# A change to a kernel

A Trainium2 kernel in Tile. Each change is traced through the code before it is run; then its result is given, and at the end why.

## The inputs

From the reference program:

~~~python
D_MODEL = 1024
BATCH = 1
SEQ = 1024
DEPTH = 1
DEC_BATCH = 8
DEC_SEQ = 8
PAST_LEN = 2048
PAGE_SIZE = 128
N_MEM = 256
MLA_HEADS = 8
QK_NOPE = 64
QK_ROPE = 32
V_HEAD = 64
Q_LORA = 256
KV_LORA = 128
MLA_W = MLA_HEADS * V_HEAD
MLA_SCALE = (QK_NOPE + QK_ROPE) ** -0.5
ROPE_BASE = 10000.0
RWKV_HEADS = 4
RWKV_N = 64
RWKV_W = RWKV_HEADS * RWKV_N
DECAY_LORA = 64
AAA_LORA = 64
SHIFT_COLS = 3 * RWKV_W + DECAY_LORA + AAA_LORA
GN_EPS = 64e-5
X_HEADS = 4
X_HEAD_DIM = 64
X_W = X_HEADS * X_HEAD_DIM
X_SCALE = X_HEAD_DIM ** -0.5
MIX_W = MLA_W + RWKV_W + X_W
IN_SPLITS = (Q_LORA, KV_LORA, QK_ROPE, MLA_W, SHIFT_COLS, RWKV_W, X_W, X_W)
IN_COLS = Q_LORA + KV_LORA + QK_ROPE + MLA_W + SHIFT_COLS + RWKV_W + X_W + X_W
Q_BLOCK = 128
RMS_EPS = 1e-6
NEG_INF = -1e30
kernel_name = 'hymba_mla_rwkv7_memory_decoder_step'
~~~

The reference program's inputs, by name, type and shape:

~~~text
x_prompt: float32 [1, 1024, 1024]
x_sample: float32 [8, 8, 1024]
mem_prompt: float32 [1, 256, 1024]
cache_ckv: float32 [1, 160, 128, 128]
cache_kpe: float32 [1, 160, 128, 32]
page_table: int32 [8, 16]
state_wkv: float32 [1, 8, 4, 64, 64]
state_shift: float32 [1, 8, 896]
cache_mem_k: float32 [1, 8, 256, 4, 64]
cache_mem_v: float32 [1, 8, 256, 4, 64]
ln_g: float32 [1, 1024]
w_in: float32 [1, 1024, 2592]
q_norm_g: float32 [1, 256]
kv_norm_g: float32 [1, 128]
w_uq: float32 [1, 256, 8, 96]
w_uk: float32 [1, 128, 8, 64]
w_uv: float32 [1, 128, 8, 64]
shift_mu: float32 [1, 896]
w0: float32 [1, 256]
w_up: float32 [1, 64, 256]
a0: float32 [1, 256]
a_up: float32 [1, 64, 256]
k_k: float32 [1, 256]
k_a: float32 [1, 256]
r_k: float32 [1, 4, 64]
lnx_g: float32 [1, 256]
lnx_b: float32 [1, 256]
mem_norm_g: float32 [1, 1024]
w_mem_kv: float32 [1, 1024, 2, 4, 64]
w_out: float32 [1, 1024, 1024]
final_g: float32 [1024]
~~~

## The kernel

This version passes the check below. Parts that the changes do not touch are left out, as marked.

~~~python
from contextlib import ExitStack
import numpy as np
import concourse.bass as bass
import concourse.tile as tile
from concourse import mybir
from concourse.bass import ds
F32 = mybir.dt.float32
F32R = mybir.dt.float32r
BF16 = mybir.dt.bfloat16
I32 = mybir.dt.int32
AF = mybir.ActivationFunctionType
ALU = mybir.AluOpType
AX = mybir.AxisListType
PSUM = bass.MemoryType.PSUM
P = 128
D = 1024
SEQ = 1024
NS = 64
NT = SEQ + NS
DB, DT = 8, 8
KT = D // P
N_MEM = 256
PAST = 2048
PAGES = 16
RMS_EPS = 1e-6
GN_EPS = 64e-5
MLA_SCALE = 96.0 ** -0.5
NEG = -1e30
CH = [(0, 368), (368, 728), (728, 1088)]
E05 = float(np.exp(-0.5))
O_CQ, O_CKV, O_KR, O_GM, O_Z, O_GR, O_QX, O_GX = 0, 256, 384, 416, 928, 1824, 2080, 2336
def consts():
# ... lines 33 to 37 left out
    pos = np.concatenate([np.arange(SEQ), PAST + np.tile(np.arange(DT), DB)]).astype(f)
# ... lines 39 to 42 left out
    sc = f(MLA_SCALE)
    nope = np.full((64, NT), sc, f)
    pe = np.concatenate([c2.T, s2.T], 0) * sc
    c["cs"] = np.stack([np.concatenate([nope, pe], 0), np.concatenate([pe, nope], 0)], 0)
    rc = np.zeros((9 * P, 64), f)
    rc[:NT, :32], rc[:NT, 32:] = c2, s2
    c["ropek"] = rc.reshape(9, P, 64).transpose(1, 0, 2)
    sel = np.zeros((P, 2, 32), f)
# ... lines 51 to 94 left out
    c["smask"] = sm
    return {k: np.ascontiguousarray(v.astype(f)) for k, v in c.items()}
def layouts(a):
    A = {k: np.asarray(v) for k, v in a.items()}
    o = {}
    x = np.concatenate([A["x_prompt"][0], A["x_sample"].reshape(NS, D)], 0)
    o["xn"] = x
    o["xT"] = x.T.reshape(KT, P, NT)
    w = A["w_in"][0]
    def mt(c0, n):
        return w[:, c0:c0 + n * P].reshape(KT, P, n, P).transpose(2, 1, 0, 3)
    o["wz"], o["wgr"], o["wqx"] = mt(O_Z, 7), mt(O_GR, 2), mt(O_QX, 2)
    o["wg"] = np.concatenate([mt(O_GM, 4), mt(O_GX, 2)], 0)
    o["wnat"] = w[:, :O_GM].reshape(KT, P, O_GM).transpose(1, 0, 2)
    o["lng"] = A["ln_g"][0].reshape(KT, P).T
    o["mng"] = A["mem_norm_g"][0].reshape(KT, P).T
    o["mem"] = A["mem_prompt"][0]
    o["memT"] = A["mem_prompt"][0].T.reshape(KT, P, N_MEM)
    o["wmem"] = A["w_mem_kv"][0].reshape(KT, P, 512)
    o["qng"] = A["q_norm_g"][0].reshape(2, P).T
# ... lines 115 to 127 left out
    o["wa"] = np.concatenate([A["w_up"][0], A["a_up"][0]], 0)
    hv = lambda n: A[n].reshape(2, P).T
    o["hv"] = np.stack([hv(n) for n in ("w0", "a0", "k_k", "k_a", "r_k", "lnx_g", "lnx_b")], 1)
    o["sshT"] = A["state_shift"][0].reshape(DB, 7, P).transpose(2, 1, 0)
# ... lines 132 to 140 left out
    o["fg"] = np.broadcast_to(A["final_g"][None], (P, D))
    return {k: np.ascontiguousarray(v) for k, v in o.items()}
OUTS = [
    ("y_prompt", (1, SEQ, D)), ("y_sample", (DB, DT, D)),
# ... lines 145 to 148 left out
class K:
    pass
def mm3(nc, out, lh, ll, rh, rl, start, stop):
    nc.tensor.matmul(out, lhsT=lh, rhs=rh, start=start, stop=False)
    nc.tensor.matmul(out, lhsT=lh, rhs=rl, start=False, stop=False)
    nc.tensor.matmul(out, lhsT=ll, rhs=rh, start=False, stop=stop)
def build(tc, A, dbg=None, upto=99):
    nc = tc.nc
    g = K()
    with ExitStack() as ctx:
        per = ctx.enter_context(tc.tile_pool(name="per", bufs=1))
        g.ident = per.tile([P, P], F32, name="ident")
        g.gate_d = tc.dram_tile([8, P, NT], F32, name="gate_d")
        g.mix_d = tc.dram_tile([8, P, NT], F32, name="mix_d")
        g.zm_d = tc.dram_tile([7, P, NT], F32, name="zm_d")
        g.lat_d = tc.dram_tile([4, P, SEQ], F32, name="lat_d")
        g.kr_d = tc.dram_tile([5, P, 2, 4, P], F32, name="kr_d")
        g.rw_d = tc.dram_tile([5, P, 6, 256], F32, name="rw_d")
        g.mix_s = per.tile([P, 4, NS], F32, name="mix_s")
        g.qxs = per.tile([P, 2, NS], F32, name="qxs")
        g.cqs = per.tile([P, 2, NS], F32, name="cqs")
        g.cks = per.tile([P, NS], F32, name="cks")
        g.ckn = per.tile([NS, P], F32, name="ckn")
        g.kps = per.tile([32, NS], F32, name="kps")
        g.dC = per.tile([P, 2, 24], F32, name="dC")
        g.nn = per.tile([P, 2, 17], F32, name="nn")
        rsb, rps = phase_a(tc, A, g)
        phase_b(tc, A, g)
        rps.release()
        rsb.release()
        phase_c(tc, A, g)
def phase_a(tc, A, g):
    nc = tc.nc
    ident = g.ident
    with ExitStack() as ctx:
        sp = ctx.enter_context(tc.tile_pool(name="p1", bufs=1))
        zp = sp
        pm = ctx.enter_context(tc.tile_pool(name="p1ps", bufs=1, space=PSUM))
        mm = lambda: pm.tile([P, 512], F32, name="mm", tag="mm", bufs=5)
        def right(name):
            q = tc.alloc_tile_pool(name=name, bufs=1, side="right")
            v = tc.alloc_tile_pool(name=name + "ps", bufs=1, side="right", space=PSUM)
            return q, v, lambda: v.tile([P, 512], F32, name="ax", tag="ax", bufs=3)
        def drop(q, v):
            v.release()
            q.release()
        np_, nps, pt = right("nat")
        lng = sp.tile([P, KT], F32, name="lng")
        nc.sync.dma_start(out=lng, in_=A["lng"])
        xh = sp.tile([P, KT, NT], F32R, name="xh")
        xl = sp.tile([P, KT, NT], F32R, name="xl")
        ss = sp.tile([P, 9], F32, name="ss")
        inv = sp.tile([P, 9], F32, name="inv")
        rep = sp.tile([P, NT], F32, name="rep")
        nc.vector.memset(ss, 1.0)
        wr = {}
        def wload(key, src):
            t = sp.tile([P, KT, P], F32, name="wr", tag="wr", bufs=2)
            nc.sync.dma_start(out=t, in_=src)
            wr[key] = t
        order = ([("qx", j, "wqx", j) for j in range(2)] + [("g", j, "wg", j) for j in (4, 5)]
                 + [("z", j, "wz", j) for j in range(7)] + [("g", 6 + j, "wgr", j) for j in range(2)]
                 + [("g", j, "wg", j) for j in range(4)])
        mpow = sp.tile([P, 1], F32, name="mpow")
        nc.vector.memset(mpow, -0.5)
        eps = sp.tile([P, 1], F32, name="eps")
        nc.vector.memset(eps, RMS_EPS)
        def rsqrt(out, ssum, n, cols):
            nc.gpsimd.tensor_scalar(out=out, in0=ssum, scalar1=1.0 / n, scalar2=RMS_EPS, op0=ALU.mult, op1=ALU.add)
            nc.gpsimd.tensor_tensor(out=out, in0=out, in1=mpow.broadcast_to([P, cols]), op=ALU.pow)
        TT = [(0, 2), (3, 5), (6, 8)]
        for ci, (a, b) in enumerate(CH):
            for k in range(KT):
                xs = np_.tile([P, 368], F32, name="xs", tag="xs", bufs=4)
                nc.sync.dma_start(out=xs[:, :b - a], in_=A["xT"][k, :, a:b])
                nc.scalar.activation(out=xh[:, k, a:b], in_=xs[:, :b - a], func=AF.Copy, scale=lng[:, k:k + 1])
                nc.vector.scalar_tensor_tensor(out=xl[:, k, a:b], in0=xs[:, :b - a], scalar=lng[:, k:k + 1],
                                               in1=xh[:, k, a:b].bitcast(F32), op0=ALU.mult, op1=ALU.subtract)
            if ci == 0:
                nc.sync.dma_start(out=ident, in_=A["ident"])
                nw = nat_weights(nc, A, np_)
            t0, t1 = TT[ci]
            for t in range(t0, t1 + 1):
                n = P if t < 8 else NS
                xn = np_.tile([P, D], F32, name="xn", tag="xn", bufs=1)
                nc.sync.dma_start(out=xn[:n], in_=A["xn"][t * P:t * P + n])
# ... lines 235 to 237 left out
            for t in range(t0, t1 + 1):
                bc = np_.tile([P, P], F32, name="bc", tag="bc", bufs=2)
                nc.gpsimd.tensor_copy(out=bc, in_=inv[:, t:t + 1].broadcast_to([P, P]))
                nc.tensor.transpose(ps[:, (t - t0) * P:(t - t0 + 1) * P], bc, ident)
            w = min(NT - t0 * P, (t1 + 1 - t0) * P)
            nc.scalar.copy(out=rep[:, t0 * P:t0 * P + w], in_=ps[:, :w])
        natural(tc, A, g, np_, mm, pt, xh, xl, inv, rsqrt, nw)
        drop(np_, nps)
        mu = sp.tile([P, 7], F32, name="mu")
        nc.sync.dma_start(out=mu, in_=A["mu"])
        omu = sp.tile([P, 7], F32, name="omu")
        nc.vector.tensor_scalar(out=omu, in0=mu, scalar1=-1.0, scalar2=1.0, op0=ALU.mult, op1=ALU.add)
        ssh = sp.tile([P, 7, 8], F32, name="ssh")
        nc.sync.dma_start(out=ssh, in_=A["sshT"])
        shc = sp.tile([P, 7, 9], F32, name="shc")
        def split_w(key, scale):
            raw = wr.pop(key)
            wh = sp.tile([P, KT, P], F32R, name="wh", tag="wh", bufs=2)
            wl = sp.tile([P, KT, P], F32R, name="wl", tag="wl", bufs=2)
            if scale == 1.0:
                nc.gpsimd.tensor_copy(out=wh, in_=raw)
                nc.vector.tensor_tensor(out=wl, in0=raw, in1=wh.bitcast(F32), op=ALU.subtract)
            else:
                nc.scalar.mul(out=wh, in_=raw, mul=scale)
                nc.vector.scalar_tensor_tensor(out=wl, in0=raw, scalar=scale, in1=wh.bitcast(F32),
                                               op0=ALU.mult, op1=ALU.subtract)
            return wh, wl
        def mtile(i):
            kind, j, src, sj = order[i]
            if i not in wr:
                wload(i, A[src][sj])
            if i + 1 < len(order):
                wload(i + 1, A[order[i + 1][2]][order[i + 1][3]])
            wh, wl = split_w(i, {"z": 1.0, "qx": 0.125}.get(kind, 0.5))
            if kind == "z":
                zt = zp.tile([P, 1 + SEQ + 72], F32, name="zt", tag="zt", bufs=2)
                zs = zt[:, 1 + SEQ:].rearrange("p (b n) -> p b n", n=9)
                nc.gpsimd.memset(zt[:, 0:1], 0.0)
                nc.gpsimd.tensor_copy(out=zs[:, :, 0], in_=ssh[:, j])
            for (a, b) in CH:
                ps = mm()
                for k in range(KT):
                    mm3(nc, ps[:, :b - a], wh[:, k], wl[:, k], xh[:, k, a:b], xl[:, k, a:b], k == 0, k == KT - 1)
                pb = min(b, SEQ)
                if kind == "z":
                    nc.vector.tensor_tensor(out=zt[:, 1 + a:1 + pb], in0=ps[:, :pb - a], in1=rep[:, a:pb], op=ALU.mult)
                    if b > SEQ:
                        nc.vector.tensor_tensor(
                            out=zs[:, :, 1:9], in0=ps[:, SEQ - a:b - a].rearrange("p (b n) -> p b n", n=8),
                            in1=rep[:, SEQ:NT].rearrange("p (b n) -> p b n", n=8), op=ALU.mult)
                elif kind == "qx":
                    nc.vector.tensor_tensor(out=g.qx[:, j, a:b], in0=ps[:, :b - a], in1=rep[:, a:b], op=ALU.mult)
                else:
                    g2 = zp.tile([P, 368], F32, name="g2", tag="g2", bufs=2)
                    nc.vector.tensor_tensor(out=g2[:, :b - a], in0=ps[:, :b - a], in1=rep[:, a:b], op=ALU.mult)
                    th = zp.tile([P, 368], F32, name="th", tag="th", bufs=2)
                    nc.scalar.activation(out=th[:, :b - a], in_=g2[:, :b - a], func=AF.Tanh)
                    gs = zp.tile([P, 368], F32, name="gs", tag="gs", bufs=2)
                    dst = gs[:, :b - a]
                    nc.vector.scalar_tensor_tensor(out=dst, in0=th[:, :b - a], scalar=1.0, in1=g2[:, :b - a],
                                                   op0=ALU.add, op1=ALU.mult)
                    nc.sync.dma_start(out=g.gate_d[j, :, a:b], in_=dst)
            if kind == "z":
                nc.gpsimd.tensor_copy(out=shc[:, j, 0:1], in_=zt[:, SEQ:SEQ + 1])
                nc.gpsimd.tensor_copy(out=shc[:, j, 1:9], in_=zs[:, :, 8])
                zm = zp.tile([P, NT + 8], F32, name="zm", tag="zm", bufs=2)
                nc.scalar.activation(out=zm, in_=zt[:, 0:NT + 8], func=AF.Copy, scale=mu[:, j:j + 1])
                nc.vector.scalar_tensor_tensor(out=zm, in0=zt[:, 1:NT + 9], scalar=omu[:, j:j + 1], in1=zm,
                                               op0=ALU.mult, op1=ALU.add)
                nc.sync.dma_start(out=g.zm_d[j, :, 0:SEQ], in_=zm[:, 0:SEQ])
                nc.sync.dma_start(out=g.zm_d[j, :, SEQ:NT].rearrange("p (b n) -> p b n", n=8),
                                  in_=zm[:, SEQ:].rearrange("p (b n) -> p b n", n=9)[:, :, 1:9])
        q, v, bank = right("mem")
        g.qx = q.tile([P, 2, NT], F32, name="qx")
        for i in range(4):
            mtile(i)
        nc.gpsimd.tensor_copy(out=g.qxs, in_=g.qx[:, :, SEQ:NT])
        kv, bdh, bdl = mem_kv(tc, A, g, q, bank)
        mem_prompt(tc, A, g, q, bank, kv, bdh, bdl)
        for i in range(4, 8):
            mtile(i)
        drop(q, v)
        q, v, bank = right("smp")
        mla_sample(tc, A, g, q, bank)
        mem_sample(tc, A, g, q, bank)
        for i in range(8, 13):
            mtile(i)
        drop(q, v)
        q, v, bank = right("ew")
        sh = q.tile([9, 7 * P], F32, name="sh")
        for a, b in ((0, 4), (4, 7)):
            ps = bank()
            for j in range(a, b):
                nc.tensor.transpose(ps[0:9, (j - a) * P:(j - a + 1) * P], shc[:, j], ident)
            nc.scalar.copy(out=sh[:, a * P:b * P], in_=ps[0:9, :(b - a) * P])
        nc.sync.dma_start(out=A["shift_p"].rearrange("a b c -> (a b) c"), in_=sh[0:1])
        nc.sync.dma_start(out=A["shift_s"].rearrange("a b c -> (a b) c"), in_=sh[1:9])
        r = rwkv_vectors(tc, A, q)
        for s in (0, 1, 2, 3, None):
            rwkv_features(tc, A, g, r, q, bank, s)
        drop(q, v)
        mtile(13)
        q, v, _ = right("rw")
        rwkv_setup(tc, A, g, q)
        for s in list(range(8)) + [None]:
            rwkv_seg(tc, A, g, q, v, s)
        for i in range(14, len(order)):
            mtile(i)
    return q, v
def nat_weights(nc, A, sp):
    W = O_GM
    nh = sp.tile([P, KT, W], F32R, name="nh")
    nl = sp.tile([P, KT, W], F32R, name="nl")
    for k in range(KT):
        r = sp.tile([P, W], F32, name="nr", tag="nr", bufs=1)
        nc.sync.dma_start(out=r, in_=A["wnat"][:, k])
        nc.gpsimd.tensor_copy(out=nh[:, k], in_=r)
        nc.vector.tensor_tensor(out=nl[:, k], in0=r, in1=nh[:, k].bitcast(F32), op=ALU.subtract)
    return nh, nl
def natural(tc, A, g, sp, mm, pt, xh, xl, inv, rsqrt, nw):
    nc = tc.nc
    ident = g.ident
    W = O_GM
    nh, nl = nw
    kvg = sp.tile([P, P], F32, name="kvg")
    nc.sync.dma_start(out=kvg, in_=A["kvg"])
    qng = sp.tile([P, 2], F32, name="qng")
    nc.sync.dma_start(out=qng, in_=A["qng"])
    rk = sp.tile([P, 9, 64], F32, name="rk")
    nc.sync.dma_start(out=rk, in_=A["ropek"])
    for t in range(9):
        n = P if t < 8 else NS
        c = slice(t * P, t * P + n)
        ps = mm()
        for k in range(KT):
            mm3(nc, ps[:n, :W], xh[:, k, c], xl[:, k, c], nh[:, k], nl[:, k], k == 0, k == KT - 1)
        nt = sp.tile([P, W], F32, name="nt", tag="nt", bufs=2)
        nc.scalar.activation(out=nt[:n], in_=ps[:n, :W], func=AF.Copy, scale=inv[:n, t:t + 1])
        jk = sp.tile([P, 256], F32, name="jk", tag="jk", bufs=2)
        s2 = sp.tile([P, 2], F32, name="s2", tag="s2", bufs=3)
# ... lines 378 to 383 left out
        cn = sp.tile([P, 256 + 128 + 128], F32, name="cn", tag="cn", bufs=2)
# ... lines 385 to 388 left out
        t1 = sp.tile([P, 32], F32, name="t1", tag="t1", bufs=2)
        nc.gpsimd.tensor_tensor(out=t1[:n, 0:16], in0=nt[:n, 400:416], in1=rk[:n, t, 32:48], op=ALU.mult)
        nc.gpsimd.tensor_tensor(out=t1[:n, 16:32], in0=nt[:n, 384:400], in1=rk[:n, t, 48:64], op=ALU.mult)
        t2 = sp.tile([P, 32], F32, name="t2", tag="t2", bufs=2)
# ... lines 393 to 399 left out
        if t < 8:
            nc.sync.dma_start(out=A["ckv_p"][0, 0, c], in_=cn[:, 256:384])
            nc.sync.dma_start(out=A["kpe_p"][0, 0, c], in_=cn[:, 384:416])
            lt = sp.tile([P, 4, P], F32, name="lt", tag="lt", bufs=2)
# ... lines 404 to 415 left out
def rwkv_vectors(tc, A, sp):
    nc = tc.nc
    r = K()
    hv = sp.tile([P, 7, 2], F32, name="hv")
    nc.sync.dma_start(out=hv, in_=A["hv"])
    r.wa = sp.tile([P, 256], F32, name="wa")
    nc.sync.dma_start(out=r.wa, in_=A["wa"])
    r.ones = sp.tile([P, 1], F32, name="rones")
    nc.vector.memset(r.ones, 1.0)
    r.scan = sp.tile([P, 512], BF16, name="rscan")
    nc.vector.memset(r.scan, 1.0)
    nc.vector.memset(r.scan.rearrange("p (a b) -> p a b", b=64)[:, :, 0:1], 0.0)
    r.scan8 = sp.tile([P, 128], BF16, name="rscan8")
    nc.vector.memset(r.scan8, 1.0)
    nc.vector.memset(r.scan8.rearrange("p (a b) -> p a b", b=8)[:, :, 0:1], 0.0)
    c = sp.tile([P, 8, 2], F32, name="rwc")
    r.c = c
    W0, A0, KK, KA, RK, LG, LB = range(7)
    sc = lambda o, i, a, b: nc.vector.tensor_scalar(out=c[:, o], in0=hv[:, i], scalar1=a, scalar2=b, op0=ALU.mult,
                                                    op1=ALU.add)
    sc(0, W0, 0.5, 0.0)
    sc(1, A0, 0.5, 0.0)
    sc(2, KA, 0.5, 0.0)
    sc(3, KA, -0.5, 1.0)
    sc(4, KK, -0.5, 0.0)
    r.kk = hv[:, KK]
    blk = sp.tile([P, P], F32, name="rblk")
    nc.sync.dma_start(out=blk, in_=A["blk"])
    r.blk = sp.tile([P, 2, P], F32, name="rblk2")
    for hp in range(2):
        nc.vector.tensor_scalar_mul(r.blk[:, hp], blk, hv[:, RK, hp:hp + 1])
    return r
def rwkv_features(tc, A, g, r, sp, bank, s):
    nc = tc.nc
    smp = s is None
    N = 64 if smp else 256
    L = 8 if smp else 64
    nch = N // 64
    T = lambda shape, tag, bufs=1, dt=F32: sp.tile(shape, dt, name="r_" + tag, tag=tag, bufs=bufs)
    ga = lambda t, n: t.rearrange("p (a n) -> p a n", n=n)
    H = (slice(0, 64), slice(64, 128))
    t0 = SEQ if smp else s * N
# ... lines 458 to 467 left out
    for hp in range(2):
# ... lines 469 to 481 left out
    for hp in range(2):
# ... lines 483 to 490 left out
    for hp in range(2):
# ... lines 492 to 501 left out
    KR = T([P, 2, 4, 128], "KR", 2)[:, :, :nch]
    for hp in range(2):
# ... lines 504 to 522 left out
    for hp in range(2):
# ... lines 524 to 526 left out
def rwkv_setup(tc, A, g, sp):
    nc = tc.nc
    r = K()
    g.rw = r
    for n, shp in (("maskA", [P, 2, 2, 64]), ("maskC", [P, 2, 64]), ("bm", [P, 6]), ("delta", [P, 2, 2, 16]),
                   ("eye2", [P, 64]), ("tb", [P, 8]), ("hv", [P, 7, 2])):
        t = sp.tile(shp, F32, name="c_" + n)
        nc.sync.dma_start(out=t, in_=A[n])
        setattr(r, n, t)
    r.lg, r.lb = r.hv[:, 5], r.hv[:, 6]
    r.mh = sp.tile([P, 1], F32, name="rmh")
    nc.vector.memset(r.mh, -0.5)
    r.S = None
def rwkv_seg(tc, A, g, sp, ps, s):
# ... lines 541 to 545 left out
    N = 64 * nch
    n2 = 2 * nch
    mi = 1 if smp else 0
    T = lambda shape, tag, bufs=1, dt=F32: sp.tile(shape, dt, name="r_" + tag, tag=tag, bufs=bufs)
    bank = lambda: ps.tile([P, 512], F32, name="rwps", tag="rw", bufs=2)
    ga = lambda t, n: t.rearrange("p (a n) -> p a n", n=n)
    H = (slice(0, 64), slice(64, 128))
    HP = [(hp, ch) for hp in range(2) for ch in range(nch)]
    i, c0, t0 = (4, 0, 0) if smp else (s // 2, 2 * (s % 2), 128 * (s % 2))
    tok = SEQ if smp else s * N
    KR = T([P, 2, 2, 128], "KR", 2)[:, :, :nch]
# ... lines 557 to 564 left out
    cc = 16 if smp else 2 * s
    nn = lambda hp, ch: g.nn[:, hp, cc + ch:cc + ch + 1]
    AK = T([P, 4, 128], "AK", 2)[:, :n2]
    ub = T([P, 4, 64], "ub", 2)[:, :n2]
    nat = T([P, 4, 384], "nat", 2)[:, :n2]
    p1, p2 = ga(bank(), 128), ga(bank(), 128)
    for c, (hp, ch) in enumerate(HP):
# ... lines 572 to 574 left out
    for c, (hp, ch) in enumerate(HP):
# ... lines 576 to 578 left out
    for c, (hp, ch) in enumerate(HP):
# ... lines 580 to 585 left out
    F = T([P, 4, 32], "F")
# ... lines 587 to 595 left out
    NA = T([P, 544], "NA")
# ... lines 597 to 616 left out
    for b0 in range(0, n2, 2):
# ... lines 618 to 624 left out
        nc.scalar.copy(out=nat[:, b0:b0 + 2, 64:320], in_=pt)
    prodt = lambda n: ga(bank()[:, :n * n2], n)
    pv = prodt(64)
    for c in range(n2):
# ... lines 629 to 635 left out
    Z = T([P, 4, 64], "Z", 2)[:, :n2]
    nc.scalar.copy(out=Z, in_=pz)
    def prod(lhs, rhs):
        p = prodt(64)
        for c in range(n2):
            for h in H:
                nc.tensor.matmul(p[h, c], lhsT=lhs[h, c], rhs=rhs[h, c], start=True, stop=True)
        return p
    if not smp:
        for lv in range(2):
            C = T([P, 4, 64], "C", 2)
# ... lines 647 to 655 left out
            Z = Z1
            if lv == 0:
                Tm = T1
    GH = T([P, 4, 128], "GH", 2)[:, :n2]
# ... lines 660 to 665 left out
    ytile = ps.tile([P, 512], F32, name="rwy", tag="rwy", bufs=1)
    py = ga(ytile[:, :64 * n2], 64)
    if smp:
        rwkv_sample_state(tc, A, g, sp, bank, T, KR, nat, AK, GH, py)
    else:
        MQ = T([P, 4, 128], "MQ", 2)
# ... lines 672 to 680 left out
        for ch in range(nch):
            S = r.S
# ... lines 683 to 713 left out
    for c in range(n2):
        nc.vector.tensor_scalar(out=yn[:, c], in0=py[:, c], scalar1=mv[:, c, 0:1], scalar2=rs[:, c:c + 1],
                                op0=ALU.subtract, op1=ALU.mult)
    pt = ga(bank()[:, :2 * N], N)
    for c, (hp, ch) in enumerate(HP):
# ... lines 719 to 721 left out
    for hp in range(2):
# ... lines 723 to 729 left out
        for hp in range(2):
# ... lines 731 to 735 left out
def rwkv_sample_state(tc, A, g, sp, bank, T, KR, nat, AK, GH, py):
# ... lines 737 to 739 left out
    H = (slice(0, 64), slice(64, 128))
# ... lines 741 to 743 left out
    nc.sync.dma_start(out=S0, in_=A["swT"])
    fl = lambda t: t.rearrange("p b k -> p (b k)")
    own = r.tb.unsqueeze(2).broadcast_to([P, 8, 64])
    for hp in range(2):
        X = {}
# ... lines 749 to 760 left out
        Q = T([P, 64], "sQ")
# ... lines 762 to 786 left out
def mem_kv(tc, A, g, sp, bank):
    nc = tc.nc
    ident = g.ident
    mng = sp.tile([P, KT], F32, name="mng")
    nc.sync.dma_start(out=mng, in_=A["mng"])
    ss = sp.tile([P, 2], F32, name="mss")
    mh = sp.tile([P, 1], F32, name="mmh")
    nc.vector.memset(mh, -0.5)
    for t in range(2):
        xn = sp.tile([P, D], F32, name="mxn", tag="a4", bufs=3)
        nc.sync.dma_start(out=xn, in_=A["mem"][t * P:(t + 1) * P])
        nc.scalar.activation(out=xn, in_=xn, func=AF.Square, accum_out=ss[:, t:t + 1])
    nc.gpsimd.tensor_scalar(out=ss, in0=ss, scalar1=1.0 / D, scalar2=RMS_EPS, op0=ALU.mult, op1=ALU.add)
    nc.gpsimd.tensor_tensor(out=ss, in0=ss, in1=mh.broadcast_to([P, 2]), op=ALU.pow)
    pk = [bank() for _ in range(2)]
    for k in range(KT):
        mr = sp.tile([P, N_MEM], F32, name="mr", tag="xg", bufs=2)
        nc.sync.dma_start(out=mr, in_=A["memT"][k])
        mth = sp.tile([P, N_MEM], F32R, name="mth", tag="xqh", bufs=2)
        mtl = sp.tile([P, N_MEM], F32R, name="mtl", tag="xql", bufs=2)
        nc.scalar.activation(out=mth, in_=mr, func=AF.Copy, scale=mng[:, k:k + 1])
        nc.vector.scalar_tensor_tensor(out=mtl, in0=mr, scalar=mng[:, k:k + 1], in1=mth.bitcast(F32),
                                       op0=ALU.mult, op1=ALU.subtract)
        wr = sp.tile([P, 512], F32, name="mwr", tag="a2", bufs=4)
        nc.sync.dma_start(out=wr, in_=A["wmem"][k])
        wh = sp.tile([P, 512], F32R, name="mwh", tag="a2", bufs=4)
        wl = sp.tile([P, 512], F32R, name="mwl", tag="a2", bufs=4)
        nc.gpsimd.tensor_copy(out=wh, in_=wr)
        nc.vector.tensor_tensor(out=wl, in0=wr, in1=wh.bitcast(F32), op=ALU.subtract)
        for t in range(2):
            c = slice(t * P, (t + 1) * P)
            mm3(nc, pk[t], mth[:, c], mtl[:, c], wh, wl, k == 0, k == KT - 1)
    kv = sp.tile([P, 2, 256], F32, name="mkv")
    kn = sp.tile([P, 2, 256], F32, name="mkn", tag="a2", bufs=4)
    for t in range(2):
        nc.scalar.activation(out=kn[:, t], in_=pk[t][:, :256], func=AF.Copy, scale=ss[:, t:t + 1])
        nc.scalar.activation(out=kv[:, t], in_=pk[t][:, 256:], func=AF.Copy, scale=ss[:, t:t + 1])
        nc.sync.dma_start(out=A["memk"].rearrange("a b m h k -> (a b m) (h k)")[t * P:(t + 1) * P], in_=kn[:, t])
        nc.sync.dma_start(out=A["memv"].rearrange("a b m h k -> (a b m) (h k)")[t * P:(t + 1) * P], in_=kv[:, t])
    bdh = sp.tile([P, 2, 512], F32R, name="bdh")
    bdl = sp.tile([P, 2, 512], F32R, name="bdl")
    nc.gpsimd.memset(bdh.bitcast(F32), 0.0)
    nc.gpsimd.memset(bdl.bitcast(F32), 0.0)
    pt = bank().rearrange("p (a m) -> p a m", a=2)
    for hp in range(2):
        for t in range(2):
            nc.tensor.transpose(pt[:, hp, t * P:(t + 1) * P], kn[:, t, hp * P:(hp + 1) * P], ident)
    for h in range(2):
        q, c = slice(h * 64, h * 64 + 64), slice(h * 256, h * 256 + 256)
        nc.scalar.copy(out=bdh[q, :, c], in_=pt[q])
        nc.vector.tensor_tensor(out=bdl[q, :, c], in0=pt[q], in1=bdh[q, :, c].bitcast(F32), op=ALU.subtract)
    return kv, bdh, bdl
def mem_prompt(tc, A, g, sp, bank, kv, bdh, bdl):
    nc = tc.nc
    ident = g.ident
    for qb in range(8):
        c = slice(qb * P, (qb + 1) * P)
        qh = sp.tile([P, 2, P], F32R, name="xqh", tag="xqh", bufs=2)
        ql = sp.tile([P, 2, P], F32R, name="xql", tag="xql", bufs=2)
        nc.gpsimd.tensor_copy(out=qh, in_=g.qx[:, :, c])
        nc.gpsimd.tensor_tensor(out=ql, in0=g.qx[:, :, c], in1=qh.bitcast(F32), op=ALU.subtract)
        gt = sp.tile([P, 2, P], F32, name="xg", tag="xg", bufs=2)
        nc.sync.dma_start(out=gt, in_=g.gate_d[4:6, :, c].rearrange("j p n -> p j n"))
        nm = sp.tile([P, 4], F32, name="xnm", tag="xnm", bufs=2)
        sm = sp.tile([P, 4], F32, name="xsm", tag="xsm", bufs=2)
        Pt = sp.tile([P, 4, 256], F32, name="xP", tag="a4", bufs=3)
        for hp in range(2):
            ps = bank()
            mm3(nc, ps, qh[:, hp], ql[:, hp], bdh[:, hp], bdl[:, hp], True, True)
            nc.vector.tensor_reduce(out=nm[:, 2 * hp:2 * hp + 2], in_=ps.rearrange("p (h m) -> p h m", h=2), axis=AX.X,
                                    op=ALU.max, negate=True)
            for h in range(2):
                i = 2 * hp + h
                nc.scalar.activation(out=Pt[:, i], in_=ps[:, h * 256:(h + 1) * 256], func=AF.Exp,
                                     bias=nm[:, i:i + 1], accum_out=sm[:, i:i + 1])
        nc.vector.reciprocal(out=sm, in_=sm)
        rb = sp.tile([P, 4, 64], F32, name="xrb", tag="xrb", bufs=2)
        nc.gpsimd.tensor_copy(out=rb, in_=sm.unsqueeze(2).broadcast_to([P, 4, 64]))
        po = bank()
        for hp in range(2):
            nc.tensor.transpose(po[:, hp * P:(hp + 1) * P], rb[:, 2 * hp:2 * hp + 2].rearrange("p a b -> p (a b)"), ident)
        for hp in range(2):
            pt = bank().rearrange("p (h m q) -> p h m q", h=2, m=2)
            for h in range(2):
                for m in range(2):
                    nc.tensor.transpose(pt[:, h, m], Pt[:, 2 * hp + h, m * P:(m + 1) * P], ident)
            PT = sp.tile([P, 2, 2, P], F32, name="xPT", tag="a2", bufs=4)
            if hp:
                nc.scalar.copy(out=PT, in_=pt)
            else:
                nc.vector.tensor_copy(out=PT, in_=pt)
            for m in range(2):
                for h in range(2):
                    i = 2 * hp + h
                    nc.tensor.matmul(po[h * 64:h * 64 + 64, 256 + hp * P:256 + (hp + 1) * P],
                                     lhsT=kv[:, m, i * 64:(i + 1) * 64], rhs=PT[:, h, m],
                                     start=m == 0, stop=m == 1)
        po = po.rearrange("p (a b q) -> p a b q", a=2, b=2)
        nc.vector.tensor_tensor(out=gt, in0=po[:, 0], in1=gt, op=ALU.mult)
        nc.vector.tensor_tensor(out=gt, in0=po[:, 1], in1=gt, op=ALU.mult)
        nc.sync.dma_start(out=g.mix_d[6:8, :, c].rearrange("j p n -> p j n"), in_=gt)
def mem_sample(tc, A, g, sp, bank):
    nc = tc.nc
    ident = g.ident
    gt = sp.tile([P, 2, NS], F32, name="sgt")
    nc.sync.dma_start(out=gt, in_=g.gate_d[4:6, :, SEQ:NT].rearrange("j p n -> p j n"))
    qb = sp.tile([P, 2, 8, 4, 8], F32, name="sqb", tag="a2", bufs=4)
    nc.gpsimd.memset(qb, 0.0)
    for hp in range(2):
        for h in range(2):
            q = slice(h * 64, h * 64 + 64)
            nc.gpsimd.tensor_copy(out=qb[q, hp, :, 2 * hp + h],
                                  in_=g.qxs[q, hp].rearrange("p (b t) -> p b t", t=8))
    po = g.po_s = bank()
    for gr in range(2):
        ps = bank()
        for i in range(4):
            b = gr * 4 + i
            kt = sp.tile([P, 2, 256], F32, name="skt", tag="a2", bufs=4)
            nc.sync.dma_start(out=kt, in_=A["mkT"][b])
            for hp in range(2):
                nc.tensor.matmul(ps[i * 32:(i + 1) * 32, :256], lhsT=qb[:, hp, b].rearrange("p h t -> p (h t)"),
                                 rhs=kt[:, hp], start=hp == 0, stop=hp == 1, tile_position=(0, i * 32))
        nm = sp.tile([P, 2], F32, name="snm", tag="snm", bufs=2)
        nc.vector.tensor_reduce(out=nm[:, 0:1], in_=ps[:, :256], axis=AX.X, op=ALU.max, negate=True)
        Pt = sp.tile([P, 256], F32, name="sP", tag="sP", bufs=1)
        nc.scalar.activation(out=Pt, in_=ps[:, :256], func=AF.Exp, bias=nm[:, 0:1], accum_out=nm[:, 1:2])
        nc.vector.reciprocal(out=nm[:, 1:2], in_=nm[:, 1:2])
        nc.vector.tensor_scalar_mul(Pt, Pt, nm[:, 1:2])
        pt = bank()
        for m in range(2):
            nc.tensor.transpose(pt[:, m * P:(m + 1) * P], Pt[:, m * P:(m + 1) * P], ident)
        PT = sp.tile([P, 2, 4, 4, 8], F32, name="sPT", tag="sPT", bufs=1)
        nc.vector.tensor_copy(out=PT.rearrange("p m b h t -> p (m b h t)"), in_=pt[:, :256])
        for i in range(4):
            b = gr * 4 + i
            vt = sp.tile([P, 2, 256], F32, name="svt", tag="a2", bufs=4)
            nc.sync.dma_start(out=vt, in_=A["mv"][b])
            for hp in range(2):
                for h in range(2):
                    j = 2 * hp + h
                    for m in range(2):
                        nc.tensor.matmul(po[h * 64:h * 64 + 64, hp * 64 + b * 8:hp * 64 + b * 8 + 8],
                                         lhsT=vt[:, m, j * 64:(j + 1) * 64], rhs=PT[:, m, i, j],
                                         start=m == 0, stop=m == 1)
    nc.vector.tensor_tensor(out=gt, in0=po[:, :128].rearrange("p (a n) -> p a n", a=2), in1=gt, op=ALU.mult)
    nc.sync.dma_start(out=g.mix_d[6:8, :, SEQ:NT].rearrange("j p n -> p j n"), in_=gt)
def mla_sample(tc, A, g, sp, bank):
    nc = tc.nc
    ident = g.ident
    fl = lambda t: t.rearrange("p h t -> p (h t)")
    css = sp.tile([P, 2, NS], F32, name="css")
    nc.sync.dma_start(out=css, in_=A["cs"][:, :, SEQ:NT].rearrange("a p n -> p a n"))
    sel = sp.tile([P, 2, 32], F32, name="sel")
    nc.sync.dma_start(out=sel, in_=A["sel"])
    wuk = sp.tile([P, 4, P], F32, name="wukT")
    nc.sync.dma_start(out=wuk, in_=A["wukT"])
    smask = sp.tile([P, 4, 64], F32, name="smask")
    nc.sync.dma_start(out=smask, in_=A["smask"])
    ptab = sp.tile([1, DB * PAGES], I32, name="ptab")
    nc.sync.dma_start(out=ptab, in_=A["pt"])
    pq = bank().rearrange("p (a h n) -> p a h n", a=2, h=4)
    for hp in range(4):
        w = sp.tile([P, 2, 256], F32, name="swq", tag="a2", bufs=4)
# ... lines 951 to 955 left out
    Q = sp.tile([P, 2, 4, NS], F32, name="sQs", tag="a2", bufs=4)
    for a in range(2):
        nc.vector.tensor_tensor(out=Q[:, a], in0=pq[:, a], in1=css[:, a].unsqueeze(1).broadcast_to([P, 4, NS]),
                                op=ALU.mult)
    qpe = sp.tile([P, 4, 8, 8, 8], F32, name="sqpe")
    nc.gpsimd.memset(qpe, 0.0)
    qlat = sp.tile([P, 8, 8, 8], F32, name="sqlat")
    bht = lambda t, a: t.rearrange("p b (h a) t -> p b h a t", a=2)[:, :, :, a]
    hbt = lambda t: t.rearrange("p (h b t) -> p b h t", h=4, b=8)
    for a in range(2):
        pp, pl = bank(), bank()
        for rep in range(4):
            nc.tensor.matmul(pp[rep * 32:(rep + 1) * 32, :256], lhsT=sel[:, a],
                             rhs=Q[:, a].rearrange("p h n -> p (h n)"), start=True, stop=True,
                             tile_position=(0, rep * 32))
        for hp in range(4):
            q = slice(a * 64, a * 64 + 64)
            nc.tensor.matmul(pl[:, hp * 64:(hp + 1) * 64], lhsT=wuk[q, hp], rhs=Q[q, a, hp], start=True, stop=True)
        for rep in range(4):
            q = slice(rep * 32, rep * 32 + 32)
            nc.vector.tensor_copy(out=bht(qpe[q, rep], a), in_=hbt(pp[q, :256]))
        nc.vector.tensor_copy(out=bht(qlat, a), in_=hbt(pl[:, :256]))
    nm = sp.tile([P, 4, 5], F32, name="smx")
    sm = sp.tile([P, 4, 5], F32, name="ssm")
    on = sp.tile([P, 4, P], F32, name="son")
    Pn = sp.tile([P, 4, 64], F32, name="sPn")
    ps = bank()
# ... lines 983 to 993 left out
    PTn = sp.tile([64, 4, P], F32, name="sPTn", tag="a2", bufs=4)
# ... lines 995 to 999 left out
                             start=True, stop=True)
    nc.vector.tensor_copy(out=on, in_=po.rearrange("p (a b) -> p a b", a=4))
    oT = sp.tile([P, 8, 8, 8], F32, name="soT")
    for q in range(4):
        po = bank()
        for qd in range(4):
            pg = []
            for i in range(2):
                f = sp.tile([P, 4 * 288 + 4], F32, name="pg", tag="pg", bufs=3)
                t, ix = f[:, :1152].rearrange("p (j c) -> p j c", j=4), f[0:1, 1152:].bitcast(I32)
                n = (2 * q + i) * PAGES + qd * 4
                nc.gpsimd.tensor_copy(out=ix, in_=ptab[0:1, n:n + 4])
                for j in range(4):
                    v = nc.sync.value_load(ix[0:1, j:j + 1], min_val=0, max_val=A["pool"].shape[0] - 1)
                    nc.sync.dma_start(out=t[:, j], in_=A["pool"][ds(v, 1)].rearrange("o p c -> (o p) c"))
                pg.append(t)
            ps = bank()
            for i in range(2):
                b, rows = 2 * q + i, slice(i * 64, i * 64 + 64)
                nc.tensor.matmul(ps[rows], lhsT=fl(qlat[:, b]), rhs=pg[i][:, :, 0:128], start=True, stop=False)
            psv = ps.rearrange("p (g k n) -> p g k n", g=4, k=4)
            for kb in range(4):
                for i in range(2):
                    b, rows = 2 * q + i, slice(i * 64, i * 64 + 64)
                    nc.tensor.matmul(psv[rows, :, kb], lhsT=fl(qpe[:, kb, b]), rhs=pg[i][:, :, 256:288], start=False,
                                     stop=kb == 3)
            nc.vector.tensor_reduce(out=nm[:, q, qd:qd + 1], in_=ps, axis=AX.X, op=ALU.max, negate=True)
            Pt = sp.tile([P, 512], F32, name="spP", tag="spP", bufs=2)
# ... lines 1028 to 1031 left out
            PT = sp.tile([P, 4, P], F32, name="spPT", tag="spPT", bufs=2)
            nc.scalar.copy(out=PT, in_=pt.rearrange("p (a b) -> p a b", a=4))
            for j in range(4):
                for i in range(2):
                    nc.tensor.matmul(po[i * 64:i * 64 + 64, qd * P:(qd + 1) * P], lhsT=PT[:, j, i * 64:i * 64 + 64],
                                     rhs=pg[i][:, j, 128:256], start=j == 0, stop=j == 3)
        m = sp.tile([P, 2], F32, name="scm", tag="scm", bufs=2)
        w = sp.tile([P, 5], F32, name="scw", tag="scw", bufs=2)
        ws = sp.tile([P, 5], F32, name="scs", tag="scs", bufs=2)
# ... lines 1041 to 1046 left out
        oc = sp.tile([P, 5, P], F32, name="soc", tag="a4", bufs=3)
# ... lines 1048 to 1055 left out
    wuv = sp.tile([P, 512], F32, name="swuv", tag="a2", bufs=4)
# ... lines 1057 to 1063 left out
def mla_prompt(tc, A, g, sp, ps):
    nc = tc.nc
    ident = g.ident
    bank = lambda: ps.tile([P, 512], F32, name="mb", tag="mb", bufs=5)
    CH2 = [(0, 512), (512, 1024)]
    idb = sp.tile([P, P], BF16, name="idb")
    nc.vector.tensor_copy(out=idb, in_=ident)
    cm = sp.tile([P, P], F32, name="cmf")
    nc.sync.dma_start(out=cm, in_=A["causal"])
    cmb = sp.tile([P, P], BF16, name="cmb")
    nc.vector.tensor_copy(out=cmb, in_=cm)
    cs = sp.tile([P, 2, SEQ], F32, name="cs")
    nc.sync.dma_start(out=cs, in_=A["cs"][:, :, 0:SEQ].rearrange("a p n -> p a n"))
    def wsplit(name, src, shape, tag, bufs):
        raw = sp.tile(shape, F32, name=name + "r", tag="wraw", bufs=2)
        nc.sync.dma_start(out=raw, in_=src)
        h = sp.tile(shape, F32R, name=name + "h", tag=tag + "h", bufs=bufs)
        l = sp.tile(shape, F32R, name=name + "l", tag=tag + "l", bufs=bufs)
        nc.gpsimd.tensor_copy(out=h, in_=raw)
        nc.vector.tensor_tensor(out=l, in0=raw, in1=h.bitcast(F32), op=ALU.subtract)
        return h, l
    lat = []
    for j in range(3):
        f = sp.tile([P, SEQ], F32, name="latr", tag="mP", bufs=3)
        nc.sync.dma_start(out=f, in_=g.lat_d[j])
        h = sp.tile([P, SEQ], F32R, name=f"lath{j}")
        l = sp.tile([P, SEQ], F32R, name=f"latl{j}")
        nc.scalar.copy(out=h, in_=f)
        nc.vector.tensor_tensor(out=l, in0=f, in1=h.bitcast(F32), op=ALU.subtract)
        lat.append((h, l))
    (ckh, ckl) = lat[2]
    kpT = sp.tile([P, SEQ], F32, name="kpT", tag="mP", bufs=3)
    nc.sync.dma_start(out=kpT, in_=g.lat_d[3])
    wkh, wkl = wsplit("wuk", A["wuk"], [P, 512], "wuk", 1)
    kh = [sp.tile([P, SEQ], F32R, name=f"keh{a}") for a in range(2)]
    kl = [sp.tile([P, SEQ], F32R, name=f"kel{a}") for a in range(2)]
    for a in range(2):
        q = slice(64 - a * 64, 128 - a * 64)
        nc.scalar.copy(out=kh[a][q], in_=kpT[q])
        nc.vector.tensor_tensor(out=kl[a][q], in0=kpT[q], in1=kh[a][q].bitcast(F32), op=ALU.subtract)
    for hp in range(4):
        if hp % 2 == 0:
            wvh, wvl = wsplit("wuv", A["wuv"][:, hp * P:(hp + 2) * P], [P, 256], "wuv", 1)
            V = sp.tile([P, 8, 256], F32, name="V", tag="V", bufs=1)
# ... lines 1108 to 1113 left out
        wqh, wql = wsplit("wuq", A["wuq"][:, hp], [P, 2, 256], "wuq", 1)
        qh, ql = [], []
        for (c0, c1) in CH2:
            p = bank()
            mm3(nc, p, wkh[:, hp * P:(hp + 1) * P], wkl[:, hp * P:(hp + 1) * P], ckh[:, c0:c1], ckl[:, c0:c1],
                True, True)
            for a in range(2):
                q = slice(a * 64, a * 64 + 64)
                nc.scalar.copy(out=kh[a][q, c0:c1], in_=p[q])
                nc.vector.tensor_tensor(out=kl[a][q, c0:c1], in0=p[q], in1=kh[a][q, c0:c1].bitcast(F32),
                                        op=ALU.subtract)
        for a in range(2):
            h_ = sp.tile([P, SEQ], F32R, name="qeh", tag="qeh", bufs=2)
            l_ = sp.tile([P, SEQ], F32R, name="qel", tag="qel", bufs=2)
            for (c0, c1) in CH2:
# ... lines 1129 to 1132 left out
                f = sp.tile([P, 512], F32, name="qf", tag="qf", bufs=2)
                nc.vector.tensor_tensor(out=f, in0=p, in1=cs[:, a, c0:c1], op=ALU.mult)
                nc.scalar.copy(out=h_[:, c0:c1], in_=f)
                nc.gpsimd.tensor_tensor(out=l_[:, c0:c1], in0=f, in1=h_[:, c0:c1].bitcast(F32), op=ALU.subtract)
            qh.append(h_)
            ql.append(l_)
        for qb in range(8):
            c = slice(qb * P, (qb + 1) * P)
            n = (qb + 1) * P
            nm = sp.tile([P, 2, 3], F32, name="mnm", tag="mnm", bufs=3)
            sm = sp.tile([P, 2, 2], F32, name="msm", tag="msm", bufs=3)
            if qb % 2 == 0:
                po = bank().rearrange("p (a q n) -> p a q n", a=2, q=2)
                gt = sp.tile([P, 2, P], F32, name="mg", tag="mg", bufs=2)
# ... lines 1147 to 1149 left out
            for a in range(2):
                ss = []
                for i in range(nb):
# ... lines 1153 to 1156 left out
                    s = bank()
                    nc.tensor.matmul(s[:, :w], lhsT=qh[a][:, c], rhs=kh[a][:, c0:c0 + w], start=True, stop=False)
                    nc.tensor.matmul(s[:, :w], lhsT=qh[a][:, c], rhs=kl[a][:, c0:c0 + w], start=False, stop=False)
                    nc.tensor.matmul(s[:, :w], lhsT=ql[a][:, c], rhs=kh[a][:, c0:c0 + w], start=False, stop=not last)
                    if last:
                        nc.tensor.matmul(s[:, m - P:m], lhsT=idb, rhs=cmb, start=False, stop=True)
# ... lines 1163 to 1168 left out
                Pt = sp.tile([P, SEQ], F32, name="mP", tag="mP", bufs=3)
# ... lines 1170 to 1177 left out
            rb = sp.tile([P, 2, 64], F32, name="mrb", tag="mrb", bufs=2)
            nc.gpsimd.tensor_copy(out=rb, in_=sm.unsqueeze(2).broadcast_to([P, 2, 64]))
            nc.tensor.transpose(po[:, 0, qb % 2], rb.rearrange("p a b -> p (a b)"), ident)
            for k0 in range(0, qb + 1, 4):
                k1 = min(qb + 1, k0 + 4)
                PTs = []
                for a in range(2):
# ... lines 1185 to 1187 left out
                    PT = sp.tile([P, 512], F32, name="mPT", tag="mPT", bufs=4)
# ... lines 1189 to 1199 left out
                nc.vector.tensor_tensor(out=gt, in0=po[:, 0], in1=gt, op=ALU.mult)
                nc.vector.tensor_tensor(out=gt, in0=po[:, 1], in1=gt, op=ALU.mult)
                nc.sync.dma_start(out=g.mix_d[hp, :, (qb - 1) * P:(qb + 1) * P], in_=gt.rearrange("p a n -> p (a n)"))
def phase_b(tc, A, g):
    with ExitStack() as ctx:
        sp = ctx.enter_context(tc.tile_pool(name="p3", bufs=1))
        ps = ctx.enter_context(tc.tile_pool(name="p3ps", bufs=1, space=PSUM))
        mla_prompt(tc, A, g, sp, ps)
def phase_c(tc, A, g):
    with ExitStack() as ctx:
        sp = ctx.enter_context(tc.tile_pool(name="p4", bufs=1))
        ps = ctx.enter_context(tc.tile_pool(name="p4ps", bufs=1, space=PSUM))
        out_proj(tc, A, g, sp, ps)
def out_proj(tc, A, g, sp, ps):
    nc = tc.nc
    fg = sp.tile([P, D], F32, name="fg")
    nc.sync.dma_start(out=fg, in_=A["fg"])
    mh = sp.tile([P, 1], F32, name="fmh")
    nc.vector.memset(mh, -0.5)
    woh = sp.tile([P, 8, D], F32R, name="woh")
    wol = sp.tile([P, 8, D], F32R, name="wol")
    for c in range(8):
        raw = sp.tile([P, D], F32, name="wor", tag="wor", bufs=2)
        nc.sync.dma_start(out=raw, in_=A["wout"][:, c])
        nc.gpsimd.tensor_copy(out=woh[:, c], in_=raw)
        nc.vector.tensor_tensor(out=wol[:, c], in0=raw, in1=woh[:, c].bitcast(F32), op=ALU.subtract)
    yp = A["y_prompt"].rearrange("a t d -> (a t) d")
    ys = A["y_sample"].rearrange("a t d -> (a t) d")
    for t in range(9):
        n = P if t < 8 else NS
        c = slice(t * P, t * P + n)
        mxh = sp.tile([P, 8, P], F32R, name="mxh", tag="mxh", bufs=2)
        mxl = sp.tile([P, 8, P], F32R, name="mxl", tag="mxl", bufs=2)
        mx = sp.tile([P, 8, P], F32, name="mx", tag="mx", bufs=2)
        if t < 8:
            nc.sync.dma_start(out=mx, in_=g.mix_d[:, :, c].rearrange("j p n -> p j n"))
        else:
            gt = sp.tile([P, 4, NS], F32, name="gts")
# ... lines 1238 to 1240 left out
        nc.scalar.copy(out=mxh[:, :, :n], in_=mx[:, :, :n])
        nc.vector.tensor_tensor(out=mxl[:, :, :n], in0=mx[:, :, :n], in1=mxh[:, :, :n].bitcast(F32), op=ALU.subtract)
        x = sp.tile([P, D], F32, name="xr", tag="xr", bufs=2)
        nc.sync.dma_start(out=x[:n], in_=A["xn"][c])
        for half in range(2):
            p = ps.tile([P, 512], F32, name="op", tag="op", bufs=4)
# ... lines 1247 to 1250 left out
        jk = sp.tile([P, D], F32, name="fj", tag="fj", bufs=2)
        s2 = sp.tile([P, 1], F32, name="fs", tag="fs", bufs=3)
# ... lines 1253 to 1257 left out
def kernel(**inputs):
# ... lines 1259 to 1263 left out
    for k, v in arrays.items():
        aps[k] = nc.dram_tensor("in_" + k, v.shape, mybir.dt.from_np(v.dtype), kind="ExternalInput").ap()
        feed["in_" + k] = v
    for k, s in OUTS:
        aps[k] = nc.dram_tensor("out_" + k, s, F32, kind="ExternalOutput").ap()
    with tile.TileContext(nc) as tc:
        build(tc, aps)
    r = run_bass_kernel_spmd(nc, [feed], core_ids=[0])
    return tuple(r.results[0]["out_" + k] for k, _ in OUTS)
~~~

## The check

Each version is built for the chip and then run in the instruction-level simulator with its race detector on. The run must end, and the outputs must be finite and agree with the reference within bounds. A version can fail by a data race, a semaphore race, a deadlock, NaN or inf, wrong values, a read of memory that it has not written, or a refusal by the build. The simulator fills memory that was never written with NaN and refuses most reads of bytes that still belong to an earlier tile. Tile gives a tile its slot at its first write; tiles of one tag take their slots in the order in which the code first writes them, while other ready work may be reordered; a deadlock over slots is found when the kernel is built.

## Change 1, to the kernel above

~~~diff
--- before.py
+++ after.py
@@ -160,12 +160,12 @@
         g.ident = per.tile([P, P], F32, name="ident")
         g.gate_d = tc.dram_tile([8, P, NT], F32, name="gate_d")
         g.mix_d = tc.dram_tile([8, P, NT], F32, name="mix_d")
+        g.qx_d = tc.dram_tile([2, P, NT], F32, name="qx_d")
         g.zm_d = tc.dram_tile([7, P, NT], F32, name="zm_d")
         g.lat_d = tc.dram_tile([4, P, SEQ], F32, name="lat_d")
         g.kr_d = tc.dram_tile([5, P, 2, 4, P], F32, name="kr_d")
         g.rw_d = tc.dram_tile([5, P, 6, 256], F32, name="rw_d")
         g.mix_s = per.tile([P, 4, NS], F32, name="mix_s")
-        g.qxs = per.tile([P, 2, NS], F32, name="qxs")
         g.cqs = per.tile([P, 2, NS], F32, name="cqs")
         g.cks = per.tile([P, NS], F32, name="cks")
         g.ckn = per.tile([NS, P], F32, name="ckn")
@@ -173,9 +173,12 @@
         g.dC = per.tile([P, 2, 24], F32, name="dC")
         g.nn = per.tile([P, 2, 17], F32, name="nn")
         rsb, rps = phase_a(tc, A, g)
-        phase_b(tc, A, g)
         rps.release()
         rsb.release()
+        mq, mps = phase_m(tc, A, g)
+        phase_b(tc, A, g)
+        mps.release()
+        mq.release()
         phase_c(tc, A, g)
 def phase_a(tc, A, g):
     nc = tc.nc
@@ -206,8 +209,8 @@
             t = sp.tile([P, KT, P], F32, name="wr", tag="wr", bufs=2)
             nc.sync.dma_start(out=t, in_=src)
             wr[key] = t
-        order = ([("qx", j, "wqx", j) for j in range(2)] + [("g", j, "wg", j) for j in (4, 5)]
-                 + [("z", j, "wz", j) for j in range(7)] + [("g", 6 + j, "wgr", j) for j in range(2)]
+        order = ([("z", j, "wz", j) for j in range(7)] + [("qx", j, "wqx", j) for j in range(2)]
+                 + [("g", j, "wg", j) for j in (4, 5)] + [("g", 6 + j, "wgr", j) for j in range(2)]
                  + [("g", j, "wg", j) for j in range(4)])
         mpow = sp.tile([P, 1], F32, name="mpow")
         nc.vector.memset(mpow, -0.5)
@@ -286,7 +289,9 @@
                             out=zs[:, :, 1:9], in0=ps[:, SEQ - a:b - a].rearrange("p (b n) -> p b n", n=8),
                             in1=rep[:, SEQ:NT].rearrange("p (b n) -> p b n", n=8), op=ALU.mult)
                 elif kind == "qx":
-                    nc.vector.tensor_tensor(out=g.qx[:, j, a:b], in0=ps[:, :b - a], in1=rep[:, a:b], op=ALU.mult)
+                    g2 = zp.tile([P, 368], F32, name="g2", tag="g2", bufs=2)
+                    nc.vector.tensor_tensor(out=g2[:, :b - a], in0=ps[:, :b - a], in1=rep[:, a:b], op=ALU.mult)
+                    nc.sync.dma_start(out=g.qx_d[j, :, a:b], in_=g2[:, :b - a])
                 else:
                     g2 = zp.tile([P, 368], F32, name="g2", tag="g2", bufs=2)
                     nc.vector.tensor_tensor(out=g2[:, :b - a], in0=ps[:, :b - a], in1=rep[:, a:b], op=ALU.mult)
@@ -307,20 +312,9 @@
                 nc.sync.dma_start(out=g.zm_d[j, :, 0:SEQ], in_=zm[:, 0:SEQ])
                 nc.sync.dma_start(out=g.zm_d[j, :, SEQ:NT].rearrange("p (b n) -> p b n", n=8),
                                   in_=zm[:, SEQ:].rearrange("p (b n) -> p b n", n=9)[:, :, 1:9])
-        q, v, bank = right("mem")
-        g.qx = q.tile([P, 2, NT], F32, name="qx")
-        for i in range(4):
-            mtile(i)
-        nc.gpsimd.tensor_copy(out=g.qxs, in_=g.qx[:, :, SEQ:NT])
-        kv, bdh, bdl = mem_kv(tc, A, g, q, bank)
-        mem_prompt(tc, A, g, q, bank, kv, bdh, bdl)
-        for i in range(4, 8):
-            mtile(i)
-        drop(q, v)
         q, v, bank = right("smp")
         mla_sample(tc, A, g, q, bank)
-        mem_sample(tc, A, g, q, bank)
-        for i in range(8, 13):
+        for i in range(7):
             mtile(i)
         drop(q, v)
         q, v, bank = right("ew")
@@ -335,13 +329,14 @@
         r = rwkv_vectors(tc, A, q)
         for s in (0, 1, 2, 3, None):
             rwkv_features(tc, A, g, r, q, bank, s)
+        for i in range(7, 10):
+            mtile(i)
         drop(q, v)
-        mtile(13)
         q, v, _ = right("rw")
         rwkv_setup(tc, A, g, q)
         for s in list(range(8)) + [None]:
             rwkv_seg(tc, A, g, q, v, s)
-        for i in range(14, len(order)):
+        for i in range(10, len(order)):
             mtile(i)
     return q, v
 def nat_weights(nc, A, sp):
@@ -843,8 +838,10 @@
         c = slice(qb * P, (qb + 1) * P)
         qh = sp.tile([P, 2, P], F32R, name="xqh", tag="xqh", bufs=2)
         ql = sp.tile([P, 2, P], F32R, name="xql", tag="xql", bufs=2)
-        nc.gpsimd.tensor_copy(out=qh, in_=g.qx[:, :, c])
-        nc.gpsimd.tensor_tensor(out=ql, in0=g.qx[:, :, c], in1=qh.bitcast(F32), op=ALU.subtract)
+        qr = sp.tile([P, 2, P], F32, name="xqr", tag="xqr", bufs=2)
+        nc.sync.dma_start(out=qr, in_=g.qx_d[:, :, c].rearrange("j p n -> p j n"))
+        nc.gpsimd.tensor_copy(out=qh, in_=qr)
+        nc.gpsimd.tensor_tensor(out=ql, in0=qr, in1=qh.bitcast(F32), op=ALU.subtract)
         gt = sp.tile([P, 2, P], F32, name="xg", tag="xg", bufs=2)
         nc.sync.dma_start(out=gt, in_=g.gate_d[4:6, :, c].rearrange("j p n -> p j n"))
         nm = sp.tile([P, 4], F32, name="xnm", tag="xnm", bufs=2)
@@ -890,13 +887,15 @@
     ident = g.ident
     gt = sp.tile([P, 2, NS], F32, name="sgt")
     nc.sync.dma_start(out=gt, in_=g.gate_d[4:6, :, SEQ:NT].rearrange("j p n -> p j n"))
+    qs = sp.tile([P, 2, NS], F32, name="qxs")
+    nc.sync.dma_start(out=qs, in_=g.qx_d[:, :, SEQ:NT].rearrange("j p n -> p j n"))
     qb = sp.tile([P, 2, 8, 4, 8], F32, name="sqb", tag="a2", bufs=4)
     nc.gpsimd.memset(qb, 0.0)
     for hp in range(2):
         for h in range(2):
             q = slice(h * 64, h * 64 + 64)
             nc.gpsimd.tensor_copy(out=qb[q, hp, :, 2 * hp + h],
-                                  in_=g.qxs[q, hp].rearrange("p (b t) -> p b t", t=8))
+                                  in_=qs[q, hp].rearrange("p (b t) -> p b t", t=8))
     po = g.po_s = bank()
     for gr in range(2):
         ps = bank()
@@ -1005,7 +1004,7 @@
         for qd in range(4):
             pg = []
             for i in range(2):
-                f = sp.tile([P, 4 * 288 + 4], F32, name="pg", tag="pg", bufs=3)
+                f = sp.tile([P, 4 * 288 + 4], F32, name="pg", tag="pg", bufs=6)
                 t, ix = f[:, :1152].rearrange("p (j c) -> p j c", j=4), f[0:1, 1152:].bitcast(I32)
                 n = (2 * q + i) * PAGES + qd * 4
                 nc.gpsimd.tensor_copy(out=ix, in_=ptab[0:1, n:n + 4])
@@ -1205,6 +1204,14 @@
         sp = ctx.enter_context(tc.tile_pool(name="p3", bufs=1))
         ps = ctx.enter_context(tc.tile_pool(name="p3ps", bufs=1, space=PSUM))
         mla_prompt(tc, A, g, sp, ps)
+def phase_m(tc, A, g):
+    q = tc.alloc_tile_pool(name="mem", bufs=1, side="right")
+    v = tc.alloc_tile_pool(name="memps", bufs=1, side="right", space=PSUM)
+    bank = lambda: v.tile([P, 512], F32, name="ax", tag="ax", bufs=3)
+    kv, bdh, bdl = mem_kv(tc, A, g, q, bank)
+    mem_prompt(tc, A, g, q, bank, kv, bdh, bdl)
+    mem_sample(tc, A, g, q, bank)
+    return q, v
 def phase_c(tc, A, g):
     with ExitStack() as ctx:
         sp = ctx.enter_context(tc.tile_pool(name="p4", bufs=1))
~~~

### Trace

1. The diff, hunk by hunk.
 - build: adds DRAM `g.qx_d` [2,128,1088] and drops the SBUF tile `g.qxs`.
 - build: releases the "rw" pools before `phase_m`, and releases the "mem" pools after `phase_b`.
 - `order`: z first, then qx, g4/g5, g6/g7, g0..g3.
 - `mtile`, "qx" branch: writes a `g2` tile and stores it to `g.qx_d`.
 - phase_a: removes the "mem" section and `mem_sample`. Runs mtile 0..6 in "smp", 7..9 in "ew", and 10.. after `rwkv_seg`.
 - `mem_prompt`: new tag `xqr`, loaded from `qx_d`. `mem_sample`: new tile `qxs`.
 - `pg`: bufs 3 to 6. `phase_m`: new, right-side pool, three `ax` banks.

2. Pools. `return q, v` gives `rsb` = SBUF pool and `rps` = PSUM pool. PSUM is released first, then SBUF. "mem" is then opened on the right in the reverse order of its later release, and p3 opens and closes inside that span. The stack order holds.

3. PSUM in phase_b. `mb` takes 5 banks and the memory pool's `ax` takes 3, which makes 8. In `mem_kv`, `pk` holds two banks and `pt` takes the third. In `mem_prompt` the sequence is ps0, ps1, po, pt0, pt1: pt0 takes the bank of ps0 after its exp, and pt1 that of ps1. `mem_sample` holds `po` while `ps` and `pt` rotate over the other two. No cycle over banks.

4. Tag `a2`, 4 slots, in "mem". Each k of `mem_kv` uses three (wr, wh, wl), all read by the end of that k's mm3. `kn` is freed after its stores and transposes. Each `PT` in `mem_prompt` ends with its matmuls. In `mem_sample`, `qb` holds one slot while kt and vt rotate through three. Closed by the finite lifetime of each tile.

5. SBUF in "smp". `pg` grows by 3 × 4624 = 13872 bytes.
 - p1: xh and xl 69632, rep 4352, wr/wh/wl 24576, zt 8776, zm 8768, g2/th/gs 8832, about 1000 small, so about 125900.
 - per: about 3400.
 - printed smp tiles: about 71900, of which pg is 27744.
 - Total about 201200 against about 212800 (the Trainium skill's SBUF page leaves about 208 KiB on trn2). Some lines of `mla_sample` are left out, so this total cannot be shown to be exact. The removed `mem_sample` takes about 2.5 KiB out of that pool. No refusal shows.

6. SBUF in phase_b. The printed p3 tiles come to about 114 KiB and "mem" to about 41 KiB (a2 8, a4 12, bdh and bdl 8, xqh/xql/xqr/xg/xrb 10, the rest small). With per that is about 160 KiB, which fits.

7. `qx_d`. mtile(7) and mtile(8) store j=0 and j=1 over the three ranges of CH, so columns 0..1087 are all covered. `mem_prompt` reads columns qb*128 up to 1023 and `mem_sample` reads 1024..1087. Both run in `phase_m`, after these stores in program order, and Tile tracks the DRAM tile. The new engine operands are SBUF F32; the GpSimd instructions touch no PSUM. Closed by `nc.sync.dma_start(out=g.qx_d[j, :, a:b], in_=g2[:, :b - a])`.

8. z and shc. Indices 0..6 are now z0..z6, run before "ew". The transposes of `shc[:, j]` and the readers of `zm_d` follow them. The scale lookup in `split_w` goes by kind, so the new indices change no factor. Closed.

9. Gate rows 4 and 5. mtile(9) is g4. mtile(10) is g5, run after the segments but before `phase_m`, whose reads are `g.gate_d[4:6, ...]`. Closed by the call order in `build`.

10. Gate rows 6 and 7: are they still written before use? In the old order the indices were qx 0–1, g4/g5 2–3, z 4–10, g6 at 11, g7 at 12. The old line `for i in range(8, 13): mtile(i)` therefore stored rows 6 and 7 before "ew" and before any `rwkv_seg`. In the new order z is 0–6, qx 7–8, g4 9, g5 10, g6 11, g7 12, g0..g3 13–16. "smp" runs 0..6, "ew" runs 7, 8, 9, then nine `rwkv_seg` calls run, then `for i in range(10, len(order))` stores g6 and g7.

11. Who consumes rows 6 and 7? The exact gate load lies in left-out lines of the RWKV functions, but the printed lines bound its place. These rows come from `wgr` at column O_GR, the gate of the RWKV heads. Output rows 0..3 of `mix_d` are gated in `mla_prompt`, and rows 6..7 in `mem_prompt` and `mem_sample` with gate rows 4:6. In `out_proj`, for t < 8, `mx` is loaded from `mix_d` and goes straight to `nc.scalar.copy(out=mxh...)` with no gate multiply; the only gate tile there, `gts` [P,4,NS], has the width of the four MLA rows of `mix_s`. So rows 4..5 of `mix_d` must already be gated when the RWKV code stores them. That code is `rwkv_features` or `rwkv_seg`, and in the new version both precede mtile(11) and mtile(12).

12. Could Tile move the later store ahead of the read? It builds its dependences from the traced order: a read traced before the write becomes write-after-read, which makes the store wait for the read. Nothing else writes `gate_d[6]` or `gate_d[7]`; `nc.sync.dma_start(out=g.gate_d[j, :, a:b], in_=dst)` is the only store. The very first RWKV gate load, columns of segment 0, thus meets DRAM bytes that no instruction has written, on every schedule. The simulator has NaN there.

13. Other places. `wr` prefetch: mtile(i) loads i+1 and pops i; gaps between sections leave one loaded tile waiting, and its two slots suffice. `g2` with 2 buffers serves both branches and is freed by its readers. `pg` with six slots only loosens reuse. The gate rows 0..3 (13..16) still precede phase_b.

14. Weighing. Pools, banks, `qx_d`, z and rows 4–5 close; smp space is not exact but shows slack. The certain fault is the read of gate rows 6–7 ahead of their stores at indices 11 and 12. Forecast: a read of never-written memory; NaN reaching `mix_d` rows 4–5 is the same fault seen later.

Verdict before the run: it reads memory that it has not written, or goes out of bounds (chance of passing: 6 in 100).

### Result

The version produced NaN or inf.

~~~text
NonfiniteError: gate_d_61 has 32768 nan elements, 100%
~~~

## Trying a fix

Steps 10 to 12 found it: `gate_d_61` is the gate tensor. Its 32768 NaN elements, 100%, match 128 × 2 × 128: rows 6 and 7 for one `rwkv_seg`, likely its load. The change of the call ranges set it off: indices 11 and 12, which ran in "smp" before, now run after the `rwkv_seg` calls; with these ranges, rows 6 and 7 need indices below 10.

~~~diff
--- before.py
+++ after.py
@@ -210,6 +210,6 @@
             nc.sync.dma_start(out=t, in_=src)
             wr[key] = t
-        order = ([("z", j, "wz", j) for j in range(7)] + [("qx", j, "wqx", j) for j in range(2)]
-                 + [("g", j, "wg", j) for j in (4, 5)] + [("g", 6 + j, "wgr", j) for j in range(2)]
+        order = ([("z", j, "wz", j) for j in range(7)] + [("g", 6 + j, "wgr", j) for j in range(2)]
+                 + [("qx", j, "wqx", j) for j in range(2)] + [("g", j, "wg", j) for j in (4, 5)]
                  + [("g", j, "wg", j) for j in range(4)])
         mpow = sp.tile([P, 1], F32, name="mpow")
~~~

`mtile(7)` and `mtile(8)` now store gate rows 6 and 7 in "ew", before every `rwkv_seg`. Index 9 is qx0; qx1, g4 and g5 become 10 to 12, still before `phase_m`. No tile, tag or slot count changes, so space stays as built. What remains is a fault in `phase_m` or `phase_b` that the early NaN hid; their reads and banks appear covered, so passing is likely. Chance of passing: 88 in 100.

The patched version passed the check.

The run confirms that the fault is gone: the outputs agree and no second fault shows; the patched version was not run on a chip. The patch cures it, since rows 6 and 7 are now stored before the segments. It adds no order beyond that. It gives up the change's own placing: qx1 and g4 run after the segments instead of in "ew". The call ranges are another place to mend: `for i in range(7, 10)` placed before "ew" is dropped could run further, to index 12, with the range after the segments cut to match; that was not tried. The larger `pg` and `phase_m` were not tested alone. The try guessed, and marked as likely, that the left-out load lies in `rwkv_seg`.

## Why change 1 failed

The deciding rule comes from the code: a row must be stored, in traced order, before its load. Tile orders a store that is traced later behind that load, so it can never feed it. Before the change, the section "smp" protected these rows, because it ran both `"wgr"` tiles ahead of "ew". On a chip (not run) the load would return leftover DRAM bytes, so the RWKV output would be wrong.

The trace in hindsight. Steps 10 to 12 decided it: the place of g6 and g7 in `order`, the absence of any other store, and the direction of the dependence. Step 11 inferred the reader from printed widths, since the gate load is left out. Its doubt, "`rwkv_features` or `rwkv_seg`", is settled as `rwkv_seg`: in the patched version the features still run before both stores, and the outputs are right.

One figure is off. Step 6 puts "mem" at "about 41 KiB"; it should be about 43, since its own listed 38 leaves out `mkv` 2, `sP` 1, `sPT` 1, and `sgt` and `qxs` 0.5 each. The verdict that it fits stands. Step 14 holds: the fault is the one it forecast, found at the load rather than later in `mix_d`. The open space sum of step 5 is settled: the program was built and ran.

To carry over. When a list of producer tiles is reordered, or the index ranges of the calls that run it change, renumber every entry and check each stored DRAM row against its first reader in traced order.
